# A change to a kernel

A Trainium2 kernel in Tile. Each change is traced through the code before it is run; then its result is given, and at the end why.

## The inputs

From the reference program:

~~~python
D_MODEL = 1024
BATCH = 1
SEQ = 256
DEPTH = 2
GRID_W = 64
N_Q_HEADS = 8
N_KV_HEADS = 2
HEAD_DIM = 64
Q_BLOCK = 128
ROPE_THETA = 10000.0
ATTN_WIDTH = N_Q_HEADS * HEAD_DIM
KV_WIDTH = N_KV_HEADS * HEAD_DIM
SGU_GROUPS = 8
SGU_WIDTH = 512
SGU_GROUP_DIM = SGU_WIDTH // SGU_GROUPS
SGU_CHUNK = 128
Q_END = ATTN_WIDTH
K_END = Q_END + KV_WIDTH
V_END = K_END + KV_WIDTH
Z_END = V_END + 2 * SGU_WIDTH
GA_END = Z_END + D_MODEL
IN_COLS = GA_END + D_MODEL
N_EXPERTS = 64
TOP_K = 8
N_GROUPS = 8
TOPK_GROUPS = 4
EXPERT_FF = 256
SHARED_FF = 256
ROUTED_SCALE = 2.5
MOE_BLOCK = 128
ALPHA = (2 * DEPTH) ** 0.25
BETA = (8 * DEPTH) ** -0.25
CTX_LEN = 256
N_MIXERS = 2
N_ATT = (DEPTH + 1) // 2
N_RWKV = DEPTH // 2
ATT_Q_HEADS = D_MODEL // HEAD_DIM
ATT_KV_HEADS = ATT_Q_HEADS // 4
ATT_GROUP = ATT_Q_HEADS // ATT_KV_HEADS
WINDOW = 128
BLOCK = 128
ROPE_BASE = 10000.0
RWKV_HEADS = D_MODEL // HEAD_DIM
DECAY_LORA = 64
ICLR_LORA = 64
GATE_LORA = 128
D_FF = 4 * D_MODEL
def setup_inputs(seed=0):
    out = dict(first_inputs(seed))
    for name, value in second_inputs(seed + 1).items():
        if name != "x":
            out[name + "_2"] = value
    return out
def setup_inputs(seed=0):
    import zlib
    import numpy as np
    out = dict(_drawn_inputs(seed))
    spreads = {}
    factors = {'q_scale': 8.0,
     'k_scale': 8.0,
     'sgu_ln_g': 8.0,
     'sgu_ln_b': 8.0,
     'b_spatial': 8.0,
     'w_branch_a': 2.785,
     'att_q_gain_2': 8.0,
     'att_k_gain_2': 8.0,
     'att_sink_2': 8.0,
     'rwkv_w1_2': 5.009,
     'rwkv_w2_2': 4.826,
     'rwkv_gn_g_2': 2.769,
     'rwkv_gn_b_2': 28.036}
    for name, (base, spread) in spreads.items():
        noise = np.random.default_rng([zlib.crc32(name.encode()), seed]).standard_normal(out[name].shape)
        drawn = base * np.exp(spread * noise) if base else spread * noise
        out[name] = jnp.asarray(drawn.astype(out[name].dtype))
    for name, factor in factors.items():
        out[name] = (out[name] * factor).astype(out[name].dtype)
    return out
~~~

## The kernel

This version passes the check below. Parts that the changes do not touch are left out, as marked.

~~~python
import copy
import math
from contextlib import ExitStack
import numpy as np
import concourse.bacc as _bacc
import concourse.bass as bass
import concourse.tile as tile
from concourse import mybir
from concourse._compat import with_exitstack
from concourse.bass_utils import run_bass_kernel_spmd
F32 = mybir.dt.float32
F32R = mybir.dt.float32r
# ... lines 13 to 17 left out
P = 128
D = 1024
KT = 8
S = 256
# ... lines 22 to 31 left out
def dap(ap, off, dims):
    return bass.AP(tensor=ap.tensor, offset=ap.offset + off, ap=[list(d) for d in dims])
class Net:
    def __init__(self, ctx, tc, inp, consts, out):
# ... lines 36 to 38 left out
        self.atag = ("acc", 4)
        self.ttag = ("tr", 2)
        self.pending = ()
        pool = lambda name, bufs, **k: ctx.enter_context(self.pool(name=name, bufs=bufs, **k))
        self.const = pool("const", 1)
        self.res = pool("res", 2)
        self.ps = pool("ps", 1, space=PSUM)
        self.sm = pool("sm", 2)
        self.dram = pool("dram", 1, space=bass.MemoryType.DRAM)
        self.setup()
    def background(self, st):
        b = copy.copy(self)
        b.side = "right"
        b.atag = b.ttag = ("bg", 2)
        b.sm = st.enter_context(b.pool(name="smb", bufs=2))
        b.modpool = st.enter_context(b.pool(name="modb"))
        return b
    def pool(self, name, bufs=1, **k):
        if "space" not in k:
            k["reuse_waits"] = "tile"
            k["side"] = self.side
        return self.tc.tile_pool(name=name, bufs=bufs, **k)
    def acc(self, shape, name="acc"):
        return self.ps.tile(shape, F32, tag=self.atag[0], name=name, bufs=self.atag[1])
    def tr(self, shape, name="tr"):
        return self.ps.tile(shape, F32, tag=self.ttag[0], name=name, bufs=self.ttag[1])
# ... lines 65 to 79 left out
    def weights(self, name, bufs, hi=0):
        st = ExitStack()
        self.wts = st.enter_context(self.pool(name=name, bufs=bufs))
        self.whi = st.enter_context(self.pool(name=name + "h", bufs=hi)) if hi else None
        return st
    def wtile(self, shape, srcs, name="w"):
        v = self.wbuf(shape, name)
        for sl, src in srcs:
            self.nc.sync.dma_start(v if sl is None else v[(slice(None),) + sl], src)
        return v
    def setup(self):
        nc, c, i = self.nc, self.const, self.i
        jp = c.tile([P, P], I32, name="jp")
        nc.gpsimd.iota(jp, pattern=[[1, P]], base=0, channel_multiplier=-1)
        self.jp = jp
        self.ident = c.tile([P, P], F32, name="ident")
        nc.vector.tensor_scalar(self.ident, jp, 0.0, None, op0=OP.is_equal)
        self.triS = c.tile([P, P], F32, name="triS")
        nc.vector.tensor_scalar(self.triS, jp, 0.0, None, op0=OP.is_gt)
        self.triI = c.tile([P, P], F32, name="triI")
        nc.vector.tensor_scalar(self.triI, jp, 0.0, None, op0=OP.is_ge)
        self.identR = c.tile([P, P], F32R, name="identR")
        nc.vector.tensor_copy(self.identR, self.ident)
        self.ios = c.tile([P, SLOT], F32, name="ios")
        nc.gpsimd.iota(self.ios, pattern=[[1, SLOT]], base=0, channel_multiplier=0,
                       allow_small_or_imprecise_dtypes=True)
        self.ioe = self.ios[:, :NE]
        self.iow = self.ios[:, :MAXOVER]
        self.ones = c.tile([P, P], F32, name="ones")
        nc.vector.memset(self.ones, 1.0)
        self.pcol = c.tile([P, 1], I32, name="pcol")
        nc.gpsimd.iota(self.pcol, pattern=[[0, 1]], base=0, channel_multiplier=1)
        pf = c.tile([P, 1], F32, name="pf")
        nc.vector.tensor_copy(pf, self.pcol)
        self.pf = pf
        self.slotp = c.tile([P, 1], F32, name="slotp")
        nc.vector.tensor_copy(self.slotp[:64], pf[:64])
        nc.vector.tensor_scalar_add(self.slotp[64:], pf[64:], -64.0)
        names = ["c", "c_2", "c_ctx_2"]
        st = c.tile([24, P], F32, name="cst0")
        for n, a in enumerate(names):
            nc.scalar.dma_start(st[8 * n:8 * n + 8, :], dap(i[a], 0, [[P, 8], [1, P]]))
        ps = self.tr([P, 24])
        self.transpose(ps, st)
        cc = c.tile([P, 24], F32, name="cc")
        nc.scalar.activation(cc, ps, AF.Silu)
        self.lhs1 = c.tile([P, KT, 32], F32, name="lhs1")
        nc.vector.tensor_copy(self.lhs1, cc[:, 0:8].unsqueeze(2).to_broadcast([P, KT, 32]))
        self.lhs2 = c.tile([P, KT, 32], F32, name="lhs2")
        nc.vector.tensor_copy(self.lhs2[:, :, 0:16], cc[:, 8:16].unsqueeze(2).to_broadcast([P, KT, 16]))
        nc.vector.tensor_copy(self.lhs2[:, :, 16:32], cc[:, 16:24].unsqueeze(2).to_broadcast([P, KT, 16]))
    def bcast(self, ap, off, n, pool, tag, name):
        t = pool.tile([P, n], F32, tag=tag, name=name, bufs=1)
        self.nc.gpsimd.dma_start(t, dap(ap, off, [[0, P], [1, n]]))
        return t
# ... lines 135 to 141 stand in the diff
                wt = self.wtile([2048], [(None, dap(w, (l * D + k * P) * 6 * D + bk * 2048, [[6 * D, P], [1, 2048]]))], "adaw")
                for g in range(4):
                    self.mm(ps[32 * g:32 * g + 32, :], lhs[:, k, :], wt[:, g * 512:(g + 1) * 512], k == k0, k > k0)
            nc.vector.tensor_tensor(acc, acc, ps, op=OP.add)
            yield 2.5
        pt = self.tr([P, 4, P], "adat")
        for s in range(4):
            self.transpose(pt[:, s, :], acc[:, s * P:(s + 1) * P])
        cols = self.modpool.tile([P, 2, 2, KT], F32, tag="modc", name="modc", bufs=3)
        for r in range(len(rows)):
            nc.vector.tensor_copy(cols[:, r].rearrange("p v (h s) -> p s v h", h=2),
                                  pt.rearrange("p s (v h r) -> p s v h r", v=2, h=2)[:, :, :, :, 16 * r])
            nc.gpsimd.dma_start(dap(rows[r], bk * 2048, [[512, 4], [1, 512]]), acc[16 * r:16 * r + 97:32, :])
        return cols
    def row(self, m, which, pl, tag="gt", bufs=1):
        t = pl.tile([P, D], F32, tag=tag, name="grow", bufs=bufs)
        self.nc.gpsimd.dma_start(t, dap(m, which * D, [[0, P], [1, D]]))
        return t
    def rstd(self, out, var, scale, eps):
        nc = self.nc
        n = out.shape[-1]
        t = self.sm.tile(list(out.shape), F32, tag=f"rs{n}", name="rs")
        nc.vector.tensor_scalar(t, var, float(scale), float(eps), op0=OP.mult, op1=OP.add)
        nc.scalar.activation(t, t, AF.Sqrt)
        nc.vector.reciprocal(out, t)
    def ln_stats(self, x, n):
        nc = self.nc
        nch = n // 512
        st = self.sm.tile([P, nch, 6], F32, tag="bst", name="bst")
        for h in range(nch):
            nc.vector.bn_stats(st[:, h, :], x[:, h * 512:(h + 1) * 512])
        mv = self.sm.tile([P, 2], F32, tag="bmv", name="bmv")
        nc.vector.bn_aggr(mv, st)
        r = self.sm.tile([P, 1], F32, tag="brs", name="brs")
        self.rstd(r, mv[:, 1:2], 1.0, 1e-5)
        return mv[:, 0:1], r
    def layer_norm(self, out, x, g, b, n, tmp):
        nc = self.nc
        mu, r = self.ln_stats(x, n)
        nc.vector.tensor_scalar(tmp, x, mu, r, op0=OP.subtract, op1=OP.mult)
        nc.vector.tensor_tensor(tmp, tmp, g, op=OP.mult)
        nc.vector.tensor_tensor(out, tmp, b, op=OP.add)
    def mod_T(self, x, sc, sh, hT):
        for t in range(2):
            self.mod_Tt(t, x[:, t, :], sc, sh, hT)
    def mod_Tt(self, t, x, sc, sh, hT):
        nc = self.nc
        for jj in range(2):
            ps = self.tr([P, 4, P], "hps")
            if hT[1] is not None:
                f = self.whi.tile([P, 4, P], F32, tag="spl", name="spl", bufs=2)
            for u in range(4):
                j = 4 * jj + u
                self.transpose(ps[:, u, :], x[:, j * P:(j + 1) * P])
# ... lines 196 to 208 left out
    def pair(self, pool, shape, tag, bufs=1):
# ... lines 210 to 240 left out
    def mm_tok(self, xT, nk, w, base, ncols, c0, width, name="mt"):
        wt, _ = self.slab(w, base, ncols, c0, width, nk)
        pss = [self.acc([P, width], name) for _ in range(2)]
# ... lines 244 to 248 left out
    def mm_wt(self, xT, nk, w, base, ncols, c0, name="mw", width=512):
        wt, h = self.slab(w, base, ncols, c0, width, nk)
        nbs = width // P
        pss = [self.acc([P, 2, S], name) for _ in range(nbs // 2)]
# ... lines 253 to 264 left out
    def mixer1(self, l, x):
        nc, tc, i = self.nc, self.tc, self.i
        row = self.dram.tile([6 * D], F32, name=f"mrow{l}")
        ada = lambda bk: self.ada_bank(i["w_ada"], i["b_ada"], l, bk, self.lhs1, [row])
        rw = self.b1.tile([P, KT, NE], F32, tag="rw", name="rw")
        rb = self.b1.tile([P, NE], F32, tag="rb", name="rb")
        with self.pool(name=f"mx{l}") as pl, self.pool(name=f"mod{l}") as self.modpool:
# ... lines 272 to 274 left out
            def later():
                for bk in (1, 2):
                    mods.append((yield from ada(bk)))
# ... lines 278 to 286 left out
            prep = ExitStack()
            pr = prep.enter_context(self.pool(name=f"prep{l}"))
# ... lines 289 to 303 left out
            for t in range(2):
# ... lines 305 to 310 left out
                ss = self.sm.tile([P, 10], F32, tag="ss", name="ss")
                nc.vector.reduce_sum(ss, sq.rearrange("p (h d) -> p h d", d=64), axis=AX.X)
                rs = self.sm.tile([P, 10], F32, tag="rsq", name="rsq")
# ... lines 314 to 352 left out
            for t in range(2):
                ge = pr.tile([P, 512], F32, tag="qkraw", name="vge")
                nc.scalar.activation(ge, pvs[t], AF.Gelu)
                tmp = pr.tile([P, 512], F32, tag="vtmp", name="vtmp")
                self.layer_norm(vln[:, t, :], ge, sg, sb, 512, tmp)
# ... lines 358 to 361 left out
            for t in range(2):
# ... lines 363 to 366 left out
                tmp = pr.tile([P, 4, P], F32, tag="vtmp", name="svt")
                nc.vector.tensor_tensor(tmp, ps, bsb, op=OP.add)
                sl = slice(t * P, (t + 1) * P)
                nc.vector.tensor_tensor(uT[:, :, sl], tmp, uT[:, :, sl], op=OP.mult)
                self.split(uT[:, :, sl], obT, slice(None), slice(None), sl)
            prep.close()
            gp = ExitStack()
            gpl = gp.enter_context(self.pool(name=f"mg{l}"))
# ... lines 375 to 385 left out
            tail = ExitStack()
            tl = tail.enter_context(self.pool(name=f"tail{l}"))
# ... lines 388 to 413 left out
            for t in range(2):
                tmp = tl.tile([P, D], F32, tag="lntmp", name="lntmp")
                self.layer_norm(x[:, t, :], x[:, t, :], lg, lb, D, tmp)
            tail.close()
            gp.close()
# ... lines 419 to 426 left out
    def attend1(self, pr, pi, qkT, vt, attT):
# ... lines 428 to 430 left out
        for t in range(2):
            mx = self.sm.tile([P, 2], F32, tag="mx", name="mx")
            nm = self.sm.tile([P, 2], F32, tag="nm", name="nm")
            p = pr.tile([P, 2, S], F32, tag="p", name="p")
            sm = self.sm.tile([P, 2], F32, tag="smx", name="smx")
            for h in range(2):
# ... lines 437 to 441 left out
                nc.scalar.activation(p[:, h, :], sps, AF.Exp, scale=0.125, bias=nm[:, h:h + 1],
                                     accum_out=sm[:, h:h + 1])
            ri = self.sm.tile([P, 2], F32, tag="ri", name="ri")
            nc.vector.reciprocal(ri, sm)
# ... lines 446 to 458 left out
    def moe(self, l, x, row, mc, mce, rw, rb):
        nc, tc, i = self.nc, self.tc, self.i
        st = ExitStack()
        pool = lambda name, bufs: st.enter_context(self.pool(name=f"{name}{l}", bufs=bufs))
        mp = pool("moe", 1)
        pre = ExitStack()
        pp = pre.enter_context(self.pool(name=f"mpre{l}", bufs=1))
# ... lines 466 to 474 left out
        nc.vector.tensor_tensor(sel, sc, rb.unsqueeze(1).to_broadcast([P, 2, NE]), op=OP.add)
# ... lines 476 to 528 left out
        for th in (128.0, 192.0):
# ... lines 530 to 552 left out
        pg = [self.acc([P, 2, S], "shp") for _ in range(2)]
# ... lines 554 to 563 left out
        for h in range(2):
            for t in range(2):
                ps = self.acc([P, 512], "shd")
# ... lines 567 to 569 left out
        pre.close()
# ... lines 571 to 573 left out
        wks = ExitStack()
        wk = wks.enter_context(self.pool(name=f"mwk{l}", bufs=2))
# ... lines 576 to 608 left out
        wks.close()
# ... lines 610 to 613 left out
        for t in range(2):
# ... lines 615 to 618 left out
            tmp = wk.tile([P, D], F32, tag="lntmp", name="lntmp", bufs=1)
            self.layer_norm(x[:, t, :], r, lg_, lb_, D, tmp)
        st.close()
# ... lines 622 to 658 left out
        ps = self.tr([P, 2, P], "posps")
# ... lines 660 to 666 left out
    def pick(self, pos, b0, wHL, mce, wk):
# ... lines 668 to 677 left out
        yield g
        for jj in range(KT // 2):
            xe = wk.tile([P, 2, ns], F32, tag="xe", name="xe", bufs=4)
            xes.append(xe)
            ps = self.acc([P, 2, ns], "gat")
# ... lines 683 to 693 left out
            yield g
# ... lines 695 to 704 left out
        yield g
    def up(self, g, p_, posT, weights, wk, nb=2):
        nc = self.nc
        gus, dn, wild = weights
        gu = self.acc([P, 512], "gu")
# ... lines 710 to 725 left out
                                gu[:, 256:].rearrange("q (p j) -> q p j", j=2), op=OP.mult)
        ohT = wk.tile([P, S], F32R, tag="ohT", name="ohT", bufs=nb + 1)
        nc.vector.tensor_scalar(ohT, bp, self.slotp, None, op0=OP.is_equal)
        return hm, ohT
    def down(self, g, p_, hm, ohT, dn, wk, nb=2):
        nc = self.nc
        hp = self.tr([P, 2, P], "hp")
        for j in range(2):
            self.transpose(hp[:, j, :], hm[:, j, :])
        hT = wk.tile([P, 2, P], F32, tag="hT", name="hTe")
        nc.scalar.copy(hT, hp)
        yH = wk.tile([P, D], F32R, tag="yH", name="yH", bufs=nb)
        yL = wk.tile([P, D], F32R, tag="yL", name="yL", bufs=nb)
        for hf in range(2):
            sl = slice(hf * 512, hf * 512 + 512)
            y = self.acc([P, 512], "yps")
            for j in range(2):
                for u in range(2):
                    self.mm(y[64 * u:64 * u + 64, :], hT[:, j, 64 * u:64 * u + 64], dn[u][:, j, sl], j == 0, j == 1)
            nc.scalar.activation(yH[:, sl], y, AF.Copy, scale=g["wsl"][:, p_:p_ + 1])
            nc.vector.scalar_tensor_tensor(yL[:, sl], y, g["wsl"][:, p_:p_ + 1], yH[:, sl], op0=OP.mult,
                                           op1=OP.subtract)
        g["ys"].append((ohT, yH, yL))
    def scatter(self, g):
        ys = g["ys"]
        for hf in range(2):
            for t in range(2):
                sl = slice(hf * 512, hf * 512 + 512)
                ps = self.acc([P, 512], "sca")
                n = 0
                for ohT, yH, yL in ys:
                    for yy in (yH, yL):
                        self.mm(ps, ohT[:, t * P:(t + 1) * P], yy[:, sl], n == 0, n == 2 * len(ys) - 1)
                        n += 1
                self.nc.vector.tensor_tensor(self.racc[:, t, sl], self.racc[:, t, sl], ps, op=OP.add)
    def overflow(self, l, mce):
        nc, tc = self.nc, self.tc
        with self.pool(name=f"ovf{l}", bufs=1) as op:
            cnt = op.tile([P, 2], F32, name="ocnt")
            nc.vector.tensor_scalar_add(cnt, self.iow[:, 0:2], float(NWILD))
            with tc.For_i(0, (MAXOVER - NWILD) // 2, 1):
                pos = op.tile([P, 2, 2], F32, name="opos")
                wt = op.tile([P, 2, 2], F32, name="owt")
                idx = op.tile([P, 2], I32, name="oidx")
                self.wild(l, cnt, 2, pos, wt, idx, op)
                pr = self.wild_weights(l, [idx[:, 0:1], idx[:, 1:2]])
                posT, wHL = self.tables(pos, wt, 2, op)
                g = drain_last(self.pick(pos, 0, wHL, mce, op))
                self.down(g, 0, *self.up(g, 0, posT, pr, op, 1), pr[1], op, 1)
                self.scatter(g)
                nc.vector.tensor_scalar_add(cnt, cnt, 2.0)
    def setup2(self):
        nc, c, i = self.nc, self.const, self.i
        names = [("norm1_g_2", 0), ("norm1_g_2", 1), ("norm2_g_2", 0), ("norm2_g_2", 1)]
# ... lines 780 to 794 stand in the diff
            rows[l] = [self.dram.tile([6 * D], F32, name=f"nrow{l}{r}") for r in range(2)]
        for b in banks:
            c = yield from self.ada_bank(self.i["ada_w_2"], self.i["ada_b_2"], l, b, self.lhs2, rows[l])
            for r in range(2):
                cm = self.cm[l][r]
                sh, sc, w = ((c[:, r, 0, :], c[:, r, 1, :], 0), (c[:, r, 1, :], None, 1), (None, c[:, r, 0, :], 1))[b]
                if sh is not None:
                    nc.vector.tensor_copy(cm[:, w, 1, :], sh)
                if sc is not None:
                    nc.vector.scalar_tensor_tensor(cm[:, w, 0, :], sc, 1.0, self.pc[:, 2 * w + l, :],
                                                   op0=OP.add, op1=OP.mult)
    def rms_T(self, src, cm, pl, hT, nb=2):
        nc = self.nc
        for t in range(2):
            xs = pl.tile([P, D], F32, tag="xs", name="xs", bufs=nb)
            if isinstance(src, bass.AP):
                nc.sync.dma_start(xs, dap(src, t * P * D, [[D, P], [1, D]]))
                a = xs
            else:
                a = src[0][:, t, :]
            ss = self.sm.tile([P, 1], F32, tag="rms2", name="rms2")
            nc.scalar.activation(hT[0][:, :, t * P:(t + 1) * P], a.rearrange("p (a b) -> p a b", b=P), AF.Square,
                                 accum_out=ss)
            rs = self.sm.tile([P, 1], F32, tag="rms3", name="rms3")
            self.rstd(rs, ss, 1.0 / D, 1e-6)
            nc.vector.tensor_scalar_mul(xs, a, rs)
            self.mod_Tt(t, xs, cm[:, 0, :], cm[:, 1, :], hT)
    def att_qkv(self, hT, rope, pl, c_, qT, kT, v, nb):
        nc, i = self.nc, self.i
        for h in range(3):
            pq = self.mm_tok(hT, KT, i["att_w_qkv_2"], 0, 1536, h * 512, 512, "aq")
            n = 8 if h < 2 else 4
            for t in range(2):
                raw = pl.tile([P, 8, 64], F32, tag="araw", name="araw", bufs=nb)[:, :n]
                nc.scalar.copy(raw.rearrange("p h d -> p (h d)"), pq[t][:, :64 * n])
                if h == 2:
                    nc.scalar.copy(v[:, t, :], pq[t][:, 256:])
                sq = pl.tile([P, 8, 64], F32, tag="asq", name="asq", bufs=nb)[:, :n]
                nc.gpsimd.tensor_tensor(sq, raw, raw, op=OP.mult)
                ss = self.sm.tile([P, n], F32, tag=f"ass{n}", name="ass")
                nc.vector.reduce_sum(ss, sq, axis=AX.X)
                rs = self.sm.tile([P, n], F32, tag=f"ars{n}", name="ars")
                self.rstd(rs, ss, 1.0 / 64, 1e-6)
                nc.vector.tensor_tensor(raw, raw, rs.unsqueeze(2).to_broadcast([P, n, 64]), op=OP.mult)
                g = c_["qg"] if h < 2 else c_["kg"]
                nc.gpsimd.tensor_tensor(raw, raw, g.unsqueeze(1).to_broadcast([P, n, 64]), op=OP.mult)
                o = raw
                if rope:
                    o = pl.tile([P, 8, 64], F32, tag="aro", name="aro", bufs=nb)[:, :n]
                    r5 = raw.rearrange("p h (rc hf d) -> p h rc hf d", rc=2, hf=2)
                    o5 = o.rearrange("p h (rc hf d) -> p h rc hf d", rc=2, hf=2)
                    s5 = sq.rearrange("p h (rc hf d) -> p h rc hf d", rc=2, hf=2)
                    for hf in range(2):
                        bc = lambda u: c_["rope"][:, t, :, u, :].unsqueeze(1).to_broadcast([P, n, 2, 16])
# ... lines 849 to 864 left out
            yield 16.0
    def att_core(self, c_, qT, kvs, oT, pl, windowed, nb):
        nc = self.nc
        nk = 2 * len(kvs)
        for pi in range(8):
            g = pi // 2
            pT = pl.tile([P, 2, nk, S], F32, tag="apT", name="apT", bufs=1)
            for t in range(2):
                nm = self.sm.tile([P, 2], F32, tag="anm", name="anm")
                sm = self.sm.tile([P, 2], F32, tag="asm", name="asm")
                p = pl.tile([P, 2, nk * P], F32, tag="ap", name="ap", bufs=nb)
                for h in range(2):
                    ps = self.acc([P, nk * P], "asps")
                    for u, (kT, v) in enumerate(kvs):
                        self.mm(ps[:, u * S:(u + 1) * S], qT[64 * h:64 * h + 64, pi, t * P:(t + 1) * P],
                                kT[64 * h:64 * h + 64, g, :], True, True)
                    if windowed:
                        o = P * (1 - t)
                        nc.vector.tensor_tensor(ps[:, o:o + P], ps[:, o:o + P], c_["wmask"][:, t, :], op=OP.add)
                    mx = self.sm.tile([P, 1], F32, tag="amx", name="amx")
                    nc.vector.reduce_max(mx, ps, axis=AX.X)
                    hd = 2 * pi + h
                    nc.vector.tensor_scalar(nm[:, h:h + 1], mx, -0.125, c_["nsink"][:, hd:hd + 1], op0=OP.mult,
                                            op1=OP.min)
                    nc.scalar.activation(p[:, h, :], ps, AF.Exp, scale=0.125, bias=nm[:, h:h + 1],
                                         accum_out=sm[:, h:h + 1])
                es = self.sm.tile([P, 2], F32, tag="aes", name="aes")
                nc.vector.tensor_tensor(es, nm, c_["nsink"][:, 2 * pi:2 * pi + 2], op=OP.subtract)
                nc.scalar.activation(es, es, AF.Exp)
                nc.vector.tensor_tensor(sm, sm, es, op=OP.add)
                ri = self.sm.tile([P, 2], F32, tag="ari", name="ari")
                nc.vector.reciprocal(ri, sm)
                for h in range(2):
                    nc.vector.tensor_scalar_mul(p[:, h, :], p[:, h, :], ri[:, h:h + 1])
                    tp = self.tr([P, nk, P], "atp")
                    for kc in range(nk):
                        self.transpose(tp[:, kc, :], p[:, h, kc * P:(kc + 1) * P])
                    nc.scalar.copy(pT[:, h, :, t * P:(t + 1) * P], tp)
            ops = self.tr([P, S], "aops")
            for kc in range(nk):
                v = kvs[kc // 2][1]
                for h in range(2):
                    self.mm(ops[64 * h:64 * h + 64, :], v[:, kc % 2, 64 * g:64 * g + 64], pT[:, h, kc, :],
                            kc == 0, kc == nk - 1)
            self.put(ops, oT, slice(None), pi)
            yield 3.0 * nk
    def add_gated(self, x, t, sl, gate, ps, pl):
        tt = pl.tile([P, 512], F32, tag="opt", name="opt", bufs=2)
        self.nc.vector.tensor_tensor(tt, ps, gate[:, sl], op=OP.mult)
        self.nc.gpsimd.tensor_tensor(x[:, t, sl], x[:, t, sl], tt, op=OP.add)
    def out_proj(self, oT, w, base, x, gate, pl, name, nk=KT):
        for h in range(2):
            po = self.mm_tok(oT, nk, w, base, D, h * 512, 512, name)
            for t in range(2):
                self.add_gated(x, t, slice(h * 512, h * 512 + 512), gate, po[t], pl)
            yield 1.75 * nk
    def load_res(self, src, pl, tag="xc"):
        x = pl.tile([P, 2, D], F32, tag=tag, name="xc", bufs=1)
        for t in range(2):
            self.nc.sync.dma_start(x[:, t, :], dap(src, t * P * D, [[D, P], [1, D]]))
        return x
# ... lines 926 to 932 stand in the diff
        with self.pool(name=f"att{r}") as pl:
            c_ = {"qg": self.bcast(i["att_q_gain_2"], 0, 64, pl, "qg", "qg"),
                  "kg": self.bcast(i["att_k_gain_2"], 0, 64, pl, "kg", "kg"),
                  "nsink": self.bcast(i["att_sink_2"], 0, 16, pl, "nsink", "nsink")}
            nc.vector.tensor_scalar_mul(c_["nsink"], c_["nsink"], -1.0)
            if r == 0:
                c_["rope"] = pl.tile([P, 2, 2, 2, 16], F32, name="rope2")
                nc.gpsimd.dma_start(c_["rope"], dap(self.cst["rope2"], 0, [[64, P], [P * 64, 2], [32, 2], [16, 2], [1, 16]]))
                c_["wmask"] = pl.tile([P, 2, P], F32, name="wmask")
                nc.vector.tensor_scalar(c_["wmask"][:, 0, :], self.jp, 0.0, -8.0e30, op0=OP.is_gt, op1=OP.mult)
                nc.vector.tensor_scalar(c_["wmask"][:, 1, :], self.jp, 0.0, -8.0e30, op0=OP.is_lt, op1=OP.mult)
            kT = pl.tile([P, 4, S], F32, name="kT")
            v = pl.tile([P, 2, 256], F32, name="v")
            kvs = [(kT, v)]
            if r == 0:
                kTc = pl.tile([P, 4, S], F32, name="kTc")
                vc = pl.tile([P, 2, 256], F32, name="vc")
                nc.sync.dma_start(kTc, dap(kvd[0], 0, [[4 * S, P], [S, 4], [1, S]]))
                nc.sync.dma_start(vc, dap(kvd[1], 0, [[512, P], [256, 2], [1, 256]]))
                kvs.append((kTc, vc))
            hT = self.pair(pl, [P, KT, S], "ho")
            with self.pool(name=f"attq{r}") as qp:
                qT = qp.tile([P, KT, S], F32, name="qT")
                with self.pool(name=f"attp{r}") as pp:
                    self.rms_T(x, cm, pp, hT, 1)
                    yield 4.0
                    yield from self.att_qkv(hT, r == 0, pp, c_, qT, kT, v, nb)
                if r == 1:
                    nc.sync.dma_start(dap(kvd[0], 0, [[4 * S, P], [S, 4], [1, S]]), kT)
                    nc.sync.dma_start(dap(kvd[1], 0, [[512, P], [256, 2], [1, 256]]), v)
                oT = self.pair(pl, [P, KT, S], "ho")
                with self.pool(name=f"attc{r}") as cp:
                    yield from self.att_core(c_, qT, kvs, oT, cp, r == 0, nb)
            yield from self.pending
            with self.pool(name=f"atto{r}") as op:
                gate = self.row(rows[r], 2, op)
# ... lines 969 to 975 stand in the diff
        nb = 2 - r
        with self.pool(name=f"mlp{l}{r}") as pl:
            hT = self.pair(pl, [P, KT, S], "hT")
            with self.pool(name=f"mlpn{l}{r}") as pn:
                self.rms_T(x, self.cm[l][r][:, 1], pn, hT, nb)
            gate = self.row(rows[r], 5, pl)
            xr = x[0] if r == 0 else self.load_res(x, pl)
            def hidden(ch):
                aT = self.pair(pl, [P, 4, S], "aT", 2)
                pu = self.mm_wt(hT, KT, i["mlp_w1_2"], l * D * FF, FF, ch * 512, "mu")
                for u in range(2):
                    sl = slice(2 * u, 2 * u + 2)
                    rl = pl.tile([P, 2, S], F32, tag="rl", name="rl", bufs=2)
                    nc.scalar.activation(rl, pu[u], AF.Relu)
                    if aT[1] is None:
                        nc.vector.tensor_tensor(aT[0][:, sl], rl, rl, op=OP.mult)
                    else:
                        nc.vector.tensor_tensor(rl, rl, rl, op=OP.mult)
                        self.split(rl, aT, slice(None), sl)
                return aT
            a = hidden(0)
            yield 14.0
            for ch in range(8):
                n = None
                if ch < 7:
                    n = hidden(ch + 1)
                    yield 14.0
# ... lines 1003 to 1009 stand in the diff
        ri = pl.tile([P, P], I32, name="rvi")
        nc.gpsimd.iota(ri, pattern=[[1, P]], base=-(P - 1), channel_multiplier=1)
        J = pl.tile([P, P], F32, name="J")
        nc.vector.tensor_scalar(J, ri, 0.0, None, op0=OP.is_equal)
        rc["J"] = J
        dec = -math.exp(-0.5)
        tri = pl.tile([P, 2, 2, P], F32, name="tri")
        same = pl.tile([P, P], F32, name="same")
        for d in range(2):
            src = self.jp if d == 0 else ri
            nc.vector.memset(same, 0.0)
            if d == 0:
                nc.vector.memset(same[:64, :64], dec)
                nc.vector.memset(same[64:, 64:], dec)
            else:
                nc.vector.memset(same[:64, 64:], dec)
                nc.vector.memset(same[64:, :64], dec)
            for kind, op in ((0, OP.is_ge), (1, OP.is_gt)):
                nc.vector.scalar_tensor_tensor(tri[:, d, kind, :], src, 0.0, same, op0=op, op1=OP.mult)
        rc["tri"] = tri
        bo = pl.tile([P, P], F32, name="bo")
        nc.vector.memset(bo, 0.0)
        nc.vector.memset(bo[:64, :64], 1.0)
        nc.vector.memset(bo[64:, 64:], 1.0)
        rc["bo"] = bo
        m = pl.tile([P, 3, 64], F32, name="rmask")
        mi = pl.tile([P, 64], I32, name="rmi")
        nc.gpsimd.iota(mi[:64], pattern=[[1, 64]], base=0, channel_multiplier=-1)
        nc.gpsimd.iota(mi[64:], pattern=[[1, 64]], base=0, channel_multiplier=-1)
        for u in range(3):
            nc.vector.tensor_scalar(m[:, u, :], mi, 0.0, None, op0=OP.is_gt if u == 1 else OP.is_ge)
        rc["mask"] = m
        nkk = pl.tile([P, KT], F32, name="nkk")
        nc.vector.tensor_scalar_mul(nkk, self.pc[:, 11, :], -1.0)
        rc["nkk"] = nkk
        half = pl.tile([P, 2, KT], F32, name="half")
        for u, n in enumerate((10, 12)):
            nc.vector.tensor_scalar_mul(half[:, u, :], self.pc[:, n, :], 0.5)
        rc["half"] = half
        r8 = pl.tile([P, 8], F32, name="r8")
        nc.vector.reduce_sum(r8, self.ident.rearrange("p (g t) -> p g t", t=16), axis=AX.X)
        rc["odd"] = odd = pl.tile([P, 1], F32, name="odd")
        nc.vector.reduce_sum(odd, r8.rearrange("p (b a) -> p a b", a=2)[:, 1, :], axis=AX.X)
        for n, sh in (("FA", [P, 48, 16]), ("FB", [P, 16, 48])):
            rc[n] = pl.tile(sh, F32, name=n)
            nc.gpsimd.memset(rc[n], 0.0)
        return rc
    def lora(self, xm, w, n, M):
        wt = self.wtile([KT, n, M // n], [((slice(None), u), dap(w, u * D * (M // n),
                                           [[M // n, P], [P * (M // n), KT], [1, M // n]])) for u in range(n)], "lw")
        ps = self.acc([M, S], "lora")
        for k in range(KT):
            self.mm(ps, wt[:, k].rearrange("p a b -> p (a b)"), xm[:, k, :], k == 0, k == KT - 1)
        return ps
    def rwkv_inputs(self, is_x, src, cm, po):
# ... lines 1065 to 1074 left out
        else:
            kTd = self.dram.tile([KT, P, S], F32, name="kTd2")
            Vd = self.dram.tile([2, P, D], F32, name="Vd2")
# ... lines 1078 to 1087 left out
        with self.pool(name=f"rsx{int(is_x)}") as pl:
# ... lines 1089 to 1109 left out
            def proj(m, dst):
                xm = mix(m)
                for h in range(2):
# ... lines 1113 to 1122 left out
                    yield 14.0
            yield 5.0
# ... lines 1125 to 1128 left out
            yield 5.0
            yield from proj(2, kT if is_x else kTd)
            if is_x:
                yield from proj(0, rT)
            xm = mix(3)
            for h in range(2):
                pv = self.mm_tok(xm, KT, i["rwkv_w_rkv_2"], 2 * D * D, D, 512 * h, 512, "rv")
                for t in range(2):
                    if is_x:
                        nc.scalar.copy(V[:, t, 512 * h:512 * h + 512], pv[t])
                    else:
                        st = stage(0)
                        nc.scalar.copy(st, pv[t])
                        nc.sync.dma_start(dap(Vd, t * P * D + 512 * h, [[D, P], [1, 512]]), st)
                yield 14.0
# ... lines 1144 to 1150 left out
    def rwkv_features(self, is_x, q, f, rc, pl, fe, iv):
# ... lines 1152 to 1170 left out
        pa = self.acc([P, 2, S], "ra")
# ... lines 1172 to 1181 left out
        pn = self.acc([P, 2, S], "rn")
# ... lines 1183 to 1212 left out
        pvr = self.acc([P, 2, 256], "rvr")
# ... lines 1214 to 1220 left out
        yield 6.0
        for d in range(2):
            sg = t_(fe, [P, 2, 256], "sg", bufs=NCOL)
            pu = self.acc([P, 2, 256], "ru")
# ... lines 1225 to 1232 left out
            for jj in range(2):
                pc_ = self.acc([P, 2, 2, P], "rcum")
# ... lines 1235 to 1295 left out
                yield 3.0
# ... lines 1297 to 1328 left out
        ps = self.tr([P, 32, 16], "r1")
# ... lines 1330 to 1334 left out
        ps = self.tr([P, 32, 16], "r1t")
# ... lines 1336 to 1356 left out
    def rwkv_scan(self, is_x, q, o, state, rc, f, oT, sp):
# ... lines 1358 to 1368 left out
        for c in range(4):
# ... lines 1370 to 1385 left out
            zy = self.acc([W, 2, 4, 64], "zy")
# ... lines 1387 to 1419 left out
            yield 4.0
# ... lines 1421 to 1464 left out
    def rwkv_ctx(self, src, st, states):
        nc = self.nc
        sp = st.enter_context(self.pool(name="rstate"))
# ... lines 1468 to 1470 left out
            states.append(s_)
        with self.pool(name="rwc") as po:
            with self.weights("wrc", 2):
                f = yield from self.rwkv_inputs(False, src, self.cm[1][1][:, 0], po)
            rc = self.rwkv_consts(po)
            with self.pool(name="rcq") as pl:
                for q in range(4):
                    with self.pool(name=f"rcf{q}") as fe:
                        o = yield from self.rwkv_features(False, q, f, rc, pl, fe, None)
                    with self.pool(name=f"rct{q}") as tp:
                        self.rwkv_inverse(o, tp, rc)
                        yield 15.0
                    with self.pool(name=f"rcs{q}") as sp:
                        yield from self.rwkv_scan(False, q, o, states[q], rc, f, None, sp)
    def rwkv_x(self, x, states, rows):
        i = self.i
        with self.pool(name="rwo") as po:
            oT = po.tile([P, KT, S], F32, name="oT")
            with self.pool(name="rwx") as px:
                with self.weights("wrx", 4, 3):
                    f = drain(self.rwkv_inputs(True, (x,), self.cm[1][0][:, 0], px))
                rc = self.rwkv_consts(px)
                with self.pool(name="rxq", bufs=2) as pl, self.pool(name="rxi") as ip, self.pool(name="rxf") as fe, \
                        self.pool(name="rxs") as sp:
                    feat, scan = copy.copy(self), copy.copy(self)
                    feat.atag = feat.ttag = ("acc", 4)
                    scan.atag, scan.ttag = ("tr", 2), ("bg", 2)
                    read = copy.copy(self)
                    read.atag = read.ttag = ("tr", 2)
                    o = drain(feat.rwkv_features(True, 0, f, rc, pl, fe, ip))
                    scan.rwkv_inverse(o, ip, rc)
                    for q in range(4):
                        n = drain(feat.rwkv_features(True, q + 1, f, rc, pl, fe, ip)) if q < 3 else None
                        Yt = drain(scan.rwkv_scan(True, q, o, states[q], rc, f, oT, sp))
                        read.rwkv_readout(q, Yt, o["V"], o["bon"], rc, f["sg"], oT, sp)
                        if n:
                            scan.rwkv_inverse(n, ip, rc)
                        o = n
            with self.weights("wro", 4, 3), self.pool(name="rwg") as pg:
                oLH = self.pair(pg, [P, KT, S], "o")
                for h in range(2):
                    sl = slice(4 * h, 4 * h + 4)
                    self.split(oT[:, sl], oLH, slice(None), sl)
                drain(self.out_proj(oLH, i["rwkv_w_o_2"], 0, x, self.row(rows[0], 2, pg), pg, "ro"))
def drain_last(gen):
    for v in gen:
        pass
    return v
def drain(gen):
    while True:
        try:
            next(gen)
        except StopIteration as e:
            return e.value
# ... lines 1525 to 1544 stand in the diff
        with bg.weights("wa", 4):
            yield from bg.ada2(1, rows, (1, 2))
    path = ctx_path()
    net.side_work = pacer(path)
    with net.pool(name="b1") as net.b1:
        for l in range(2):
            with net.weights(f"wm{l}", 4, 2):
                r = net.mixer1(l, x)
            with net.weights(f"we{l}", 7):
                net.moe(l, *r)
    drain(path)
    with net.weights("w2", 4, 2):
        drain(weave(net.attention(0, (x,), rows[0], kvd), late_path()))
        drain(net.mlp(0, 0, (x,), rows[0]))
    net.rwkv_x(x, states, rows[1])
    with net.weights("wm", 8, 3):
        drain(net.mlp(1, 0, (x,), rows[1]))
    net.store_res(x, out)
def weave(gen, side):
    for c in gen:
        yield c
        c = next(side, None)
        if c is not None:
            yield c
    yield from side
def pacer(gen):
    debt = [0.0]
    def work(us):
        debt[0] += us
        while debt[0] > 0:
            c = next(gen, None)
            if c is None:
                return
            debt[0] -= c
    return work
def shape_consts():
    t = np.arange(S)
    row = (t // 64 - 2).astype(np.float32)
    col = (t % 64 - 32).astype(np.float32)
    inv = (np.float32(10000.0) ** (-np.arange(16, dtype=np.float32) / np.float32(16))).astype(np.float32)
    ang = np.concatenate([row[:, None] * inv, col[:, None] * inv], -1).astype(np.float32)
    rope1 = np.stack([np.cos(ang), np.sin(ang)], 1).astype(np.float32)
    rows, cols = (t // 64).astype(np.float32), (t % 64).astype(np.float32)
    fr = (np.float32(10000.0) ** (-np.arange(16, dtype=np.float32) / np.float32(16))).astype(np.float32)
    a2 = np.stack([rows[:, None] * fr, cols[:, None] * fr], 1).astype(np.float32)
    rope2 = np.stack([np.cos(a2), np.sin(a2)], 2).astype(np.float32)
    return {"rope1": rope1, "rope2": rope2}
def kernel(**inputs):
    nc = _bacc.Bacc("TRN2", target_bir_lowering=False, num_devices=1)
    arrays, inp, consts = {}, {}, {}
    for name, value in inputs.items():
        a = np.ascontiguousarray(np.asarray(value))
        arrays[f"in_{name}_dram"] = a
        inp[name] = nc.dram_tensor(f"in_{name}_dram", a.shape, mybir.dt.from_np(a.dtype), kind="ExternalInput").ap()
# ... lines 1599 to 1606 left out
~~~

## The check

Each version is built for the chip and then run in the instruction-level simulator with its race detector on. The run must end, and the outputs must be finite and agree with the reference within bounds. A version can fail by a data race, a semaphore race, a deadlock, NaN or inf, wrong values, a read of memory that it has not written, or a refusal by the build. The simulator fills memory that was never written with NaN and refuses most reads of bytes that still belong to an earlier tile. Tile gives a tile its slot at its first write; tiles of one tag take their slots in the order in which the code first writes them, while other ready work may be reordered; a deadlock over slots is found when the kernel is built. The race detector takes semaphore waits and drains, with what follows from them, as order. Queue order serves between TensorE's matmuls and transposes, except in the row-tile case below; on another engine it does not order a compute instruction's write after an earlier compute instruction's read, whatever the distance. It also counts as data races, when nothing orders them, two engines on one PSUM bank and 32-partition quadrant, reads included; two matmuls from different row tiles of one tiling mode into one bank and quadrant; and two Pool instructions in which different Q7 cores both read or both write the same 16 partitions, the cores being counted from each operand's start partition. A wait on an engine's compute instruction covers its earlier compute instructions. Most reads of SBUF or PSUM bytes last written under another tensor's name are refused, padding included.

## Change 1, to the kernel above

~~~diff
--- before.py
+++ after.py
@@ -135,7 +135,7 @@
     def ada_bank(self, w, b, l, bk, lhs, rows):
         nc = self.nc
         acc = self.sm.tile([P, 512], F32, tag="adab", name="adab", bufs=1)
-        nc.gpsimd.dma_start(acc, dap(b, l * 6 * D + 4 * bk * 512, [[512, 4], [0, 32], [1, 512]]))
+        nc.sync.dma_start(acc, dap(b, l * 6 * D + 4 * bk * 512, [[512, 4], [0, 32], [1, 512]]))
         for k0 in range(0, KT, 2):
             ps = self.acc([P, 512], "adaps")
             for k in range(k0, k0 + 2):
@@ -780,15 +780,16 @@
         names += [("rwkv_mu_2", m) for m in range(6)]
         names += [("rwkv_a0_2", 0), ("rwkv_k_k_2", 0), ("rwkv_k_a_2", 0), ("rwkv_r_k_2", 0)]
         n = len(names) * 8
-        st = self.sm.tile([P, P], F32, tag="adab", name="cst2", bufs=1)
+        tmp = ExitStack()
+        st = tmp.enter_context(self.pool(name="cst2")).tile([P, P], F32, name="cst2")
         for q, (a, l) in enumerate(names):
             nc.gpsimd.dma_start(st[8 * q:8 * q + 8, :], dap(i[a], l * D, [[P, 8], [1, P]]))
         ps = self.tr([P, n])
         self.transpose(ps, st[:n, :])
+        tmp.close()
         self.pc = c.tile([P, len(names), KT], F32, name="pc")
         nc.vector.tensor_copy(self.pc.rearrange("p a b -> p (a b)"), ps)
         self.cm = [[c.tile([P, 2, 2, KT], F32, name=f"cm{l}{r}") for r in range(2)] for l in range(2)]
-        self.xcd = self.dram.tile([S, D], F32, name="xcd")
     def ada2(self, l, rows, banks):
         nc = self.nc
         if rows[l] is None:
@@ -926,7 +927,7 @@
     def store_res(self, x, dst):
         for t in range(2):
             self.nc.sync.dma_start(dap(dst, t * P * D, [[D, P], [1, D]]), x[:, t, :])
-    def attention(self, r, x, rows, kvd):
+    def attention(self, r, x, rows, kvd, xcd=None):
         nc, i = self.nc, self.i
         nb = 2 - r
         cm = self.cm[0][r][:, 0]
@@ -969,7 +970,7 @@
                 xr = x[0] if r == 0 else self.load_res(x, op)
                 yield from self.out_proj(oT, i["att_w_o_2"], 0, xr, gate, op, "ao")
                 if r == 1:
-                    self.store_res(xr, self.xcd)
+                    self.store_res(xr, xcd)
     def mlp(self, l, r, x, rows):
         nc, i = self.nc, self.i
         FF = 4 * D
@@ -1003,7 +1004,7 @@
                 yield from self.out_proj(a, i["mlp_w2_2"], (l * FF + ch * 512) * D, xr, gate, pl, "w2", 4)
                 a = n
             if r == 1:
-                self.store_res(xr, self.xcd)
+                self.store_res(xr, x)
     def rwkv_consts(self, pl):
         nc, i = self.nc, self.i
         rc = {}
@@ -1525,20 +1526,22 @@
 @with_exitstack
 def tile_net(ctx, tc, inp, consts, out):
     net = Net(ctx, tc, inp, consts, out)
-    net.setup2()
     x = net.load_x()
     bst = ctx.enter_context(ExitStack())
-    bg = net.background(bst)
+    bg = None
     ctx_2 = dap(inp["ctx_2"], 0, [[D, S], [1, D]])
-    xcd = dap(net.xcd, 0, [[D, S], [1, D]])
+    xcd = dap(net.dram.tile([S, D], F32, name="xcd"), 0, [[D, S], [1, D]])
     kvd = [net.dram.tile([P, 4 * S], F32, name="kTd"), net.dram.tile([P, 512], F32, name="vd")]
     rows = [None, None]
     states = []
     def ctx_path():
+        nonlocal bg
+        net.setup2()
+        bg = net.background(bst)
         with bg.weights("wb", 2):
             yield from bg.ada2(0, rows, (0,))
             bg.pending = bg.ada2(0, rows, (1, 2))
-            yield from weave(bg.attention(1, ctx_2, rows[0], kvd), bg.pending)
+            yield from weave(bg.attention(1, ctx_2, rows[0], kvd, xcd), bg.pending)
             yield from weave(bg.mlp(0, 1, xcd, rows[0]), bg.ada2(1, rows, (0,)))
         yield from bg.rwkv_ctx(xcd, bst, states)
     def late_path():
~~~

### Trace

1. The hunks in order.
 - `ada_bank`: the bias load into `acc` (tag "adab", [P, 512] F32, SBUF) moves from the gpsimd queue to the sync queue, with the same source pattern.
 - `setup2`: the staging tile `st` [P, P] leaves `self.sm` tag "adab" for its own pool "cst2", closed after the transpose. `self.xcd` is no longer made.
 - `attention`: a new argument `xcd=None`, used as the store destination when r == 1.
 - `mlp`: when r == 1 the result is stored to `x` instead of `self.xcd`.
 - `tile_net`: `xcd` is allocated there. `setup2()` and `background(bst)` move into the generator `ctx_path`, with `nonlocal bg`.

2. Bias load: is the operand legal on the sync queue? The destination is `acc`, 128 partitions of 512 F32. The source is `[[512, 4], [0, 32], [1, 512]]`, which is 4·32·512 = 65536 elements, equal to 128·512.
 - Partition 0 gets row 4·bk, partition 31 the same row, partition 32 the next, partition 127 the fourth. That matches `ps[32 * g:32 * g + 32, :]`.
 - The Trainium skill's page "DMA: Bandwidth & Descriptors" ties transpose to HWDGE, and cast and accumulate to SWDGE. It also says that a source may repeat. This load does not transpose or accumulate.
 - A cast would arise only from a bias that is not F32. The array's dtype is not printed. The neighbouring `w_ada` goes by sync into tiles of `wbuf`, whose body is left out. Nothing printed suggests a narrower bias.
 - The slowest dims are 4 and 128, so k = 4 engines. That is 128 runs of 2 KiB, about 32 data descriptors per engine against the 65,535 limit. The completion count is still 16. Legal, and only slower.

3. Does the queue move lose an order? The readers of `acc` are the vector add, the transposes and the row store `nc.gpsimd.dma_start(dap(rows[r], ...), acc[...])`. The next `acc` of the tag (bufs=1) is written by sync after those reads. Formerly the store and the next load shared the gpsimd queue, but that queue order never was completion order. Tile tracks the accesses and emits the waits itself. For bk = 0, 1, 2 the slot goes load, four adds, transposes, stores, release, next load, on whichever queue. Nothing is left unordered.

4. Could the sync queue block? The bias load is traced ahead of the `adaw` loads of its own bank. It needs the previous bank's stores, which need that bank's adds, which need `adaw` loads already traced earlier on sync. Everything it waits for lies before it, so no cycle forms.

5. `setup2` staging. `len(names)` is 4 + 6 + 4 = 14, so n = 112. The loop fills rows 8q to 8q+7 for q = 0 to 13, that is rows 0 to 111. The transpose reads `st[:n, :]`, exactly those rows. Rows 112 to 127 are never read. The name "cst2" is both pool and tile, and all written bytes carry that tile's name.
 - Does `tmp.close()` come too early? It follows the traced transpose, the last reader of `st`. `pc` is copied from `ps` in PSUM, which does not belong to that pool. Later users of the bytes wait, since the pool is managed by Tile with `reuse_waits`.

6. The new place of the call: `setup2` now runs at the first `next(gen)` in `pacer`, inside `mixer1` with left pools open. Is the pool stack still nested? "cst2" is opened and closed inside one uninterrupted call, with no `yield` between, so it is the top left pool while it lives. It takes 512 bytes per partition, and at that moment no right pool has been opened yet. The first `side_work` call stands in left-out lines, and its exact spot does not matter for this nesting.
 - `pc` and `cm` are added to `const` while later pools are open. `self.sm` gains tags in the same way, such as "ss" within `prep`, so a pool does grow after others open above it.

7. Why the staging had to leave "adab": `net.ada_bank` can be suspended at `yield 2.5` with its `acc` live in `net.sm`, bufs=1. With "cst2" in its own pool, `setup2` asks for no "adab" slot. Its only contended tile is `ps = self.tr([P, n])`, 112·4 = 448 bytes in one bank, tag "tr" with 2 slots. Its write needs `st`, which depends on gpsimd loads of inputs and, for its bytes, on earlier-traced users of released tiles, and its reader is one vector copy into `pc`. If `mixer1` holds "tr" tiles at that point, their readers do not depend on `pc` or `cm`, so they can run and free a slot. No cycle.

8. Attributes of the copied object: `background` does `copy.copy(self)`, now later than before. Does `bg` get `pc` and `cm`? `net.setup2()` sets them on `net` on the line above, so yes; the reads in `ada2` (`self.cm[l][r]`, `self.pc`) find them.
 - The copy now carries `net`'s `wts`, `whi`, `modpool`, `b1` and `side_work`. `background` overwrites `side`, `atag`, `ttag`, `sm` and `modpool`. `bg.weights("wb", 2)` sets `wts`, and sets `whi` to None because hi = 0. The pair of `weights` fields is thus fresh before first use.
 - `side_work` in `bg` would re-enter a running generator if a shared method called it. The printed bodies that `bg` runs (`attention`, `mlp`, `ada2`, `out_proj`, `att_core`) never call it, and previously `bg` was copied before `net.side_work` was assigned. The bodies of `slab`, `mm_tok` and `mm_wt` are left out, so that is not closed by a printed line.

9. Pool order on the right side: `smb` and `modb` enter `bst` first, then "wb" opens and closes, then `rstate` enters `bst` in `rwkv_ctx`. `bst` was entered in `ctx` after the base pools and unwinds before them. The order on that side is as before. `late_path` reads `bg` only after `drain(path)`, when the `nonlocal` has set it.

10. `xcd`: `dap(net.dram.tile([S, D]), 0, [[D, S], [1, D]])` gives an AP with that tensor and offset. `store_res(xr, xcd)` calls `dap(dst, t * P * D, ...)`, which uses `.tensor` and `.offset`, both present. Rows 0–127 at t = 0, 128–255 at t = 1: all 256 are written.
 - The only r = 1 attention call passes `xcd`, so the None default is never stored to.
 - In `mlp(0, 1, xcd, ...)`, `x` is that same AP. `rms_T` tests `isinstance(src, bass.AP)` and reads it, `load_res(x, pl)` reads it, and the final store rewrites it. The tensor is the same DRAM tile, so Tile sees the store after the reads, and `rwkv_ctx(xcd, ...)` reads after the store. The first write, in `attention`, precedes the first read.
 - No other printed line uses `self.xcd`.

11. Weighing. The riskiest new access is the late `setup2` in the middle of `mixer1`, with its `tr` tile and new left pool. It is closed by `tmp.close()` in the same uninterrupted call and by `bg = net.background(bst)` following `net.setup2()`. The bias load on sync is legal in shape and has its waits from Tile. Remaining doubt lies in left-out uses of `side_work` or `self.xcd`, and in the unseen bias dtype. The forecast is that the version runs through and agrees with the reference.

Verdict before the run: it passes the check (chance of passing: 84 in 100).

### Result

The version passed the check.

## Why change 1 passed

A near version deadlocked:

~~~text
DeadlockException: Deadlock detected!
Tile rw_7939 (needed by I-9487, InstDMACopy from kernel.py::388) is waiting for a slot of tag 'rw' (without tag= or offset=, a tile's tag is its name) of pool 'b1' (bufs=1); all of that tag's slots are held by rw_119.
Tile rb_7940 (needed by I-9488, InstDMACopy from kernel.py::389) is waiting for a slot of tag 'rb' (without tag= or offset=, a tile's tag is its name) of pool 'b1' (bufs=1); all of that tag's slots are held by rb_120.
Tile cst2_984 (needed by I-985, InstDMACopy from kernel.py::785) is waiting for a slot of tag 'adab' of pool 'sm' (bufs=1); all of that tag's slots are held by adab_398.
[cut]
~~~

From that version to this one:

~~~diff
--- before.py
+++ after.py
@@ -781,9 +781,11 @@
         names += [("rwkv_a0_2", 0), ("rwkv_k_k_2", 0), ("rwkv_k_a_2", 0), ("rwkv_r_k_2", 0)]
         n = len(names) * 8
-        st = self.sm.tile([P, P], F32, tag="adab", name="cst2", bufs=1)
+        tmp = ExitStack()
+        st = tmp.enter_context(self.pool(name="cst2")).tile([P, P], F32, name="cst2")
         for q, (a, l) in enumerate(names):
             nc.gpsimd.dma_start(st[8 * q:8 * q + 8, :], dap(i[a], l * D, [[P, 8], [1, P]]))
         ps = self.tr([P, n])
         self.transpose(ps, st[:n, :])
+        tmp.close()
         self.pc = c.tile([P, len(names), KT], F32, name="pc")
         nc.vector.tensor_copy(self.pc.rearrange("p a b -> p (a b)"), ps)
~~~

The place most likely to break is `net.setup2()` moved into `ctx_path`, which `pacer` advances while `mixer1` is being traced. `ada_bank` takes `acc` from `self.sm`, `tag="adab"`, `bufs=1`, and can stop at `yield 2.5` with the tile still needed.

The near version also drew `st` from that tag. Its message says cst2_984 waits for a slot of 'adab' held by adab_398. The 'rw' and 'rb' lines, with tiles of a much later number, are likely knock-on waits.

The message does not print the rest of the cycle. It is likely this: adab_398 is freed only after the transposes into `pt = self.tr([P, 4, P], "adat")`. That tile is first written after `ps = self.tr([P, n])` of `setup2`, because tiles of one tag are first written in code order. That `ps` needs `st`, and `st` needs adab_398's slot.

The rule, from the check's text and the message, is that a one-slot tag cannot serve a tile whose use must come before the holder's last use.

`st = tmp.enter_context(self.pool(name="cst2")).tile(...)` removes the wait, and `tmp.close()` follows the last reader. The kernel before the change shared the tag safely because `net.setup2()` ran before `mixer1`.

On a chip. No chip run of this version is shown, and a pass in the simulator leaves that open.

The trace in hindsight. Step 7 decided it: it names the live `acc`, `yield 2.5`, `bufs=1` and the separate pool. 

Step 11 credits `tmp.close()`, while the line that prevents the deadlock is the pool of its own, as step 7 says.

Recounted: 4 + 6 + 4 = 14 names, 112 rows, 448 bytes of PSUM, 4·32·512 = 65536 elements, 128 runs over k = 4 engines, 32 each.

Steps 6 and 7 rest on left-out `side_work` calls; adab_398's hold supports the suspension. Step 8's re-entry doubt and step 2's bias dtype rest on unprinted lines; the pass shows that neither stopped the build or the simulator run.

To carry over. When set-up code moves into a generator that runs between another generator's yields, check each one-slot tag it takes against tiles that the suspended code still has to use, including the order in which both take a second shared tag.
